# A change to a kernel

A Trainium2 kernel in Tile for eight cores. Each change is traced through the code before it is run; then its result is given, and at the end why.

## The inputs

From the reference program:

~~~python
D_MODEL = 2048
BATCH = 1
SEQ = 256
DEPTH = 1
HEAD_DIM = 128
ROPE_THETA = 10000.0
Q_BLOCK = 128
NEG_INF = -1e30
FOX_HEADS = 6
NSA_HEADS = 4
CMP_LEN = 32
CMP_STRIDE = 16
CMP_HIDDEN = 256
SLC_LEN = 64
SLC_TOPN = 16
WIN = 512
SLC_FORCE = 1e4
DSA_HEADS = 6
DSA_KV_RANK = 256
IDX_HEADS = 16
IDX_DIM = 64
IDX_TOPK_MAX = 256
D_FF = ((8 * D_MODEL + 3 * 256 - 1) // (3 * 256)) * 256
PLE_DIM = 256
ALPHA = (2 * DEPTH) ** 0.25
BETA = (8 * DEPTH) ** -0.25
IN_COLS = sum(w for _, w in SPLITS)
kernel_name = 'hybrid_fox_nsa_dsa_deepnorm'
_drawn_inputs = setup_float32
def setup_float32(seed: int = 0) -> dict:
    key = jax.random.key(0)
    ks = jax.random.split(key, 24)
    L, D = DEPTH, D_MODEL
    cw = CMP_LEN * HEAD_DIM
    def nrm(k, shape, s):
        return jax.random.normal(k, shape, jnp.float32) * s
    return {
        'x': nrm(ks[0], (BATCH, SEQ, D), 1.0),
        'p': nrm(ks[1], (DEPTH, BATCH, SEQ, PLE_DIM), 1.0),
        'w_in': nrm(ks[2], (L, D, IN_COLS), D ** -0.5),
        'fox_f_bias': 3.0 + nrm(ks[3], (L, FOX_HEADS), 0.5),
        'nsa_pe_k': nrm(ks[4], (L, CMP_LEN, HEAD_DIM), 0.1),
        'nsa_pe_v': nrm(ks[5], (L, CMP_LEN, HEAD_DIM), 0.1),
        'nsa_cmp_k1': nrm(ks[6], (L, cw, CMP_HIDDEN), cw ** -0.5),
        'nsa_cmp_k2': nrm(ks[7], (L, CMP_HIDDEN, HEAD_DIM), CMP_HIDDEN ** -0.5),
        'nsa_cmp_v1': nrm(ks[8], (L, cw, CMP_HIDDEN), cw ** -0.5),
        'nsa_cmp_v2': nrm(ks[9], (L, CMP_HIDDEN, HEAD_DIM), CMP_HIDDEN ** -0.5),
        'dsa_kv_norm': 1.0 + nrm(ks[10], (L, DSA_KV_RANK), 0.02),
        'dsa_kv_up': nrm(ks[11], (L, DSA_KV_RANK, 2 * HEAD_DIM), DSA_KV_RANK ** -0.5),
        'w_br_fox': nrm(ks[12], (L, FOX_HEADS * HEAD_DIM, D), (FOX_HEADS * HEAD_DIM) ** -0.5),
        'w_br_nsa': nrm(ks[13], (L, NSA_HEADS * HEAD_DIM, D), (NSA_HEADS * HEAD_DIM) ** -0.5),
        'w_br_dsa': nrm(ks[14], (L, DSA_HEADS * HEAD_DIM, D), (DSA_HEADS * HEAD_DIM) ** -0.5),
        'w_out': nrm(ks[15], (L, D, D), BETA * D ** -0.5),
        'ln1_g': 1.0 + nrm(ks[16], (L, D), 0.02),
        'ln1_b': nrm(ks[17], (L, D), 0.02),
        'w_ffn_in': nrm(ks[18], (L, D, 2 * D_FF), BETA * D ** -0.5),
        'w_ffn_out': nrm(ks[19], (L, D_FF, D), BETA * D_FF ** -0.5),
        'ln2_g': 1.0 + nrm(ks[20], (L, D), 0.02),
        'ln2_b': nrm(ks[21], (L, D), 0.02),
        'w_ple_in': nrm(ks[22], (L, PLE_DIM, D), BETA * PLE_DIM ** -0.5),
        'w_ple_gate': nrm(ks[23], (L, D, D), D ** -0.5),
    }
def setup_float32(seed=0):
    import zlib
    import numpy as np
    out = dict(_drawn_inputs(seed))
    spreads = {}
    factors = {'nsa_pe_k': 8.0,
     'nsa_pe_v': 7.818,
     'nsa_cmp_k1': 3.347,
     'nsa_cmp_k2': 3.238,
     'dsa_kv_norm': 8.0,
     'ln1_g': 8.341,
     'ln1_b': 8.123,
     'ln2_g': 8.657,
     'ln2_b': 8.327,
     'fox_f_bias': 3.867}
    for name, (base, spread) in spreads.items():
        noise = np.random.default_rng([zlib.crc32(name.encode()), seed]).standard_normal(out[name].shape)
        drawn = base * np.exp(spread * noise) if base else spread * noise
        out[name] = jnp.asarray(drawn.astype(out[name].dtype))
    for name, factor in factors.items():
        out[name] = (out[name] * factor).astype(out[name].dtype)
    return out
def setup_inputs():
    return {k: jnp.asarray(v).astype(jnp.bfloat16) for k, v in setup_float32(0).items()}
~~~

## The kernel

This version passes the check below. Parts that the changes do not touch are left out, as marked.

~~~python
import numpy as np
import ml_dtypes
import concourse.bass as bass
from concourse import mybir
BF = mybir.dt.bfloat16
F32 = mybir.dt.float32
I32 = mybir.dt.int32
ALU = mybir.AluOpType
ACT = mybir.ActivationFunctionType
AX = mybir.AxisListType
ALL8 = ("core_a", "core_b", "hbm")
NEG = -1e30
ALPHA = 2.0 ** 0.25
S = 256
# ... lines 15 to 28 left out
def _rope(pos, dim):
# ... lines 30 to 34 left out
    cc = np.concatenate([c, c] * reps, 0)
    ss = np.concatenate([-s, s] * reps, 0)
    return cc.astype(np.float32), ss.astype(np.float32)
def _consts():
# ... lines 39 to 54 left out
    for i in range(2):
        L = np.zeros((128, 96), np.float32)
# ... lines 57 to 66 left out
    put("rep4", R4)
    put("rep3", R4[:, :96].copy())
    L = np.zeros((128, 128), np.float32)
    for m in range(128):
        b, o = divmod(m, 64)
        L[b * 64 + (o + 32) % 64, m] = 1
    put("perm64", L)
    L = np.zeros((128, 256), np.float32)
    for m in range(128):
# ... lines 76 to 87 stand in the diff
    for r in range(8):
        qp = 32 * r + np.arange(32)
        kp = np.arange(256)
        core[r, :32, :256] = np.where(kp[None, :] <= qp[:, None], 0.0, NEG)
        ce = np.arange(15) * 16 + 31
        m = np.where(ce[None, :] <= qp[:, None], 0.0, NEG)
# ... lines 94 to 103 left out
    g[:, 512:527], g[:, 527:542] = _rope(np.arange(15) * 16 + 31, 128)
    cf = np.zeros((8, 128, 129), np.float32)
    for r in range(8):
        qp = 32 * r + np.arange(32)
        cf[r, :, 0:32], cf[r, :, 32:64] = _rope(qp, 128)
        cf[r, :, 64:96], cf[r, :, 96:128] = _rope(qp, 64)
        cf[r, :, 128] = np.tile((qp >= 31).astype(np.float32), 4)
    return bf.astype(ml_dtypes.bfloat16), off, core.astype(ml_dtypes.bfloat16), f, cf, g.astype(ml_dtypes.bfloat16)
SLOTS = np.array([
    [4626 + 128 * 0, 768, 0, 1536],
    [4626 + 128 * 1, 1024, 256, 1664],
    [4626 + 128 * 2, 1280, 512, 1792],
# ... lines 116 to 123 stand in the diff
    out = outs[0]
    pid = nc.sync.partition_id()
    vpid = nc.vector.partition_id()
    cb, off, ccb, cf, ccf, cg = _consts()
    d_cb = nc.inline_tensor(cb, name="c_bf")
    d_ccb = nc.inline_tensor(ccb, name="c_corebf")
    d_cf = nc.inline_tensor(cf, name="c_f32")
    d_cg = nc.inline_tensor(cg, name="c_rope")
    d_ccf = nc.inline_tensor(ccf, name="c_coref32")
    d_slots = nc.inline_tensor(SLOTS, name="c_slots")
    V, A, T, G, SP = nc.vector, nc.scalar, nc.tensor, nc.gpsimd, nc.sync
    with tc.sbuf_pool(name="sb", bufs=1) as sb, tc.psum_pool(name="ps", bufs=8) as ps:
        def sbt(shape, dt, name, tag=None):
            return sb.tile(shape, dt, name=name, tag=tag or name)
        def pst(shape, dt, name):
            return ps.tile(shape, dt, name=name, tag="b")
        bufE = sbt([128, 4128], BF, "bufE")
        e2 = bufE[:, 0:4096].rearrange("p (r j t) -> p r j t", r=8, j=2)
        xT = sbt([128, 16, 256], BF, "xT")
        iq = sbt([128, 8, 32], F32, "iq")
        hs = sbt([64, 8, 15], BF, "hs")
        v1 = sbt([128, 8, 2, 128], BF, "v1")
        q1 = sbt([128, 8, 2, 32], BF, "q1")
        bufA = sbt([128, 4096], BF, "bufA")
        bufB = sbt([128, 4096], BF, "bufB")
        oF = bufA[:, 0:1536].rearrange("p (r h q) -> p r h q", r=8, h=6)
        oN = bufA[:, 1536:2560].rearrange("p (r h q) -> p r h q", r=8, h=4)
        oD = bufA[:, 2560:4096].rearrange("p (r h q) -> p r h q", r=8, h=6)
# ... lines 152 to 157 left out
        shared = [t[:] for t in (bufE, iq, hs, v1, q1, bufA, bufB, xT, *st)]
        chain = []
        def load(out, in_, depth=3, eng=None, after=None):
            i = (eng or SP).dma_start(out=out, in_=in_)
            if after is not None:
                tc.add_manual_dep(i.ins, after.ins.name, mybir.DependencyInfo(mybir.DependencyClass.Sync, mybir.DependencyReason.DATA), reason="load after send")
            if depth:
                if len(chain) >= depth:
                    tc.add_manual_dep(i.ins, chain[-depth].ins.name, mybir.DependencyInfo(mybir.DependencyClass.Sync, mybir.DependencyReason.DATA), reason="load throttle")
                chain.append(i)
            return i
# ... lines 169 to 180 stand in the diff
        wg = [sbt([128, 16, 256], BF, f"wg{b}") for b in range(3)]
        ccbt = sbt([128, 336], BF, "ccbt")
        ccft = sbt([128, 129], F32, "ccft")
        pe = sbt([64, 128], BF, "pe")
        w1 = sbt([128, 2, 32, 32], BF, "w1")
# ... lines 186 to 192 stand in the diff
        pt = sbt([128, 2, 256], BF, "pt")
        wpi = sbt([128, 2, 256], BF, "wpi")
        wfi = sbt([128, 16, 2, FF], BF, "wfi")
        ET = mybir.EngineType
        MS = tc.manual_schedule(engines={ET.PE, ET.DVE, ET.Activation, ET.SP, ET.Pool})
        with tc.collective(replica_groups=[list(range(8))], shared_outs=shared, sems=22) as cc, MS:
            sems = list(cc.sems)
            def bcast(sem, dst, src, repeat=None, rearrange=None):
                kw = dict(repeat=repeat) if repeat else dict(rearrange=rearrange)
                return cc.remote_dma_broadcast_einops(dst, src, remote_sem=sem, **kw)
            def C(name, p=128):
                o, n = off[name]
                return cbt[0:p, o:o + n]
            PERM64 = cfx[:, 0:128]
            DUP = cfx[:, 128:256]
            PDUP = cfx[:, 256:384]
            ISEL = cfx[:, 384:416]
            A.dma_start(out=xt[:, :, 0:512], in_=xv[:, :, 0:512])
            SP.dma_start(out=cbt[:, 0:128], in_=d_cb[:, 0:128])
# ... lines 212 to 225 stand in the diff
            mrhs = sbt([128, 256], BF, "mrhs")
            drhs = sbt([128, 256], BF, "drhs")
            one6 = sbt([6, 256], F32, "one6")
            eps6 = sbt([128, 2], F32, "eps6")
            G.memset(eps6[:, 0:1], 1e-6)
            G.memset(eps6[:, 1:2], 1e-5)
            G.memset(drhs[:], 0.0)
# ... lines 233 to 239 stand in the diff
                wup = pst([128, 256], F32, "wup")
                for _ in range(n):
                    T.matmul(wup[:], zero[:, 0:128], zero[:], start=True, stop=True)
            warm(6)
            for c in range(4):
                pp = pst([128, 4, 256], BF, "pp")
                for k in range(4):
                    for t in range(2):
                        kt = c * 4 + k
                        T.transpose(pp[:, k, t * 128:(t + 1) * 128], xt[:, t, kt * 128:(kt + 1) * 128], C("ident"))
                V.tensor_copy(xT[:, c * 4:c * 4 + 2, :], pp[:, 0:2])
                A.copy(xT[:, c * 4 + 2:c * 4 + 4, :], pp[:, 2:4])
                warm(3)
            def proj(w, m=128):
                zp = pst([m, 256], F32, "zp")
                for kt in range(16):
                    T.matmul(zp[:], w(kt), xT[:, kt, :], start=(kt == 0), stop=(kt == 15))
                return zp
            th = sbt([128, 3, 2, 2, 128], BF, "th")
            def gate(b, m):
                zp = proj(lambda kt: wg[b][:, kt, m * 128:(m + 1) * 128])
# ... lines 261 to 378 stand in the diff
                    V.max(m8[:], scw[:])
                    yield
# ... lines 381 to 384 left out
                V.tensor_tensor(drhs[0:32, :], scw[:], ccbt[0:32, 0:256], ALU.add)
                yield
            tk_it = topk()
# ... lines 388 to 398 stand in the diff
            A.copy(pes[:].rearrange("p a b -> p (a b)"), pep[:])
            ssp = pst([128, 2], F32, "ssp")
            for t in range(2):
                for k in range(2):
# ... lines 403 to 428 stand in the diff
            V.reciprocal(rr[:, 1], rr[:, 0])
# ... lines 430 to 463 stand in the diff
            tk()
            V.tensor_tensor(qr[:], qt[:, 0], qt[:, 1], ALU.add)
            raw = sbt([128, 2, 2, 16, 16], BF, "raw")
            for kv in range(2):
# ... lines 468 to 499 stand in the diff
                return nm
            def sexp(sc, nm, P, n, name):
                pe_ = sbt([P, n, 256], BF, name + "p")
                sm = sbt([P, n], F32, name + "sm")
                for i in range(n):
                    A.activation(pe_[:, i, :], sc[:, i, :], ACT.Exp, bias=nm[:, i:i + 1], accum_out=sm[:, i:i + 1])
                return pe_, sm
            def snorm(pe_, sm, n):
                for i in range(n):
                    V.tensor_scalar(pe_[:, i, :], pe_[:, i, :], sm[:, i:i + 1], None, ALU.mult)
            def strans(pe_, P, n, name, ev):
                tp = pst([128, n, 2, P], BF, name + "tp")
                for i in range(n):
                    for kt in range(2):
                        T.transpose(tp[:, i, kt, :], pe_[:, i, kt * 128:(kt + 1) * 128], C("ident", P)[:, 0:P])
                pT = sbt([128, n, 2, P], BF, name + "pT")
# ... lines 516 to 570 stand in the diff
                for kt in range(2):
# ... lines 572 to 577 stand in the diff
                T.matmul(kcp[:], w2[0:32, r, :], hs[0:32, r, :], start=(r == 0), stop=(r == 7))
            vcp = pst([15, 128], F32, "vcp")
            for r in range(8):
                T.matmul(vcp[:], hs[32:64, r, :], w2[32:64, r, :], start=(r == 0), stop=(r == 7), tile_position=(32, 0))
# ... lines 582 to 584 left out
            A.activation(vc[:], vcp[:], ACT.Copy, scale=0.5)
            kcr = pst([128, 15], F32, "kcr")
            T.matmul(kcr[:], C("perm128"), kcs[:], start=True, stop=True)
            kct = sbt([128, 2, 15], F32, "kct")
            V.tensor_tensor(kct[:, 0, :], kcs[:], cgt[:, 512:527], ALU.mult)
            V.tensor_tensor(kct[:, 1, :], kcr[:], cgt[:, 527:542], ALU.mult)
            kcc = sbt([128, 15], BF, "kcc")
            V.tensor_tensor(kcc[:], kct[:, 0, :], kct[:, 1, :], ALU.add)
# ... lines 593 to 599 stand in the diff
            csm = sbt([128, 1], F32, "csm")
            A.activation(cpe[:], csc[:], ACT.Exp, bias=cnm[:], accum_out=csm[:])
            V.reciprocal(csm[:], csm[:])
            V.tensor_scalar(cpe[:], cpe[:], csm[:], gsg[:, 0:1], ALU.mult, ALU.mult)
            ctp = pst([15, 128], BF, "ctp")
            T.transpose(ctp[:], cpe[:], C("ident"))
# ... lines 606 to 608 left out
            for i in range(2):
                for kt in range(2):
                    T.matmul(on[:], vsw[:, i, kt, :], pTn[:, i, kt, :], start=(i == 0 and kt == 0), stop=False)
            T.matmul(on[:], vc[:], cpT[:], start=False, stop=True)
            oN_ev = V.tensor_copy(oT[:, 6:10, :].rearrange("p h q -> p (h q)"), on[:])
# ... lines 614 to 621 stand in the diff
            wo = sbt([128, 16, 256], BF, "wo", tag="WA")
# ... lines 623 to 628 stand in the diff
                    for k in range(0, 16, step):
                        load(wfi[:, k:k + step, ab, lo:hi], wfiv[:, k:k + step, bass.ds(pid * FF + ab * 5632 + lo, hi - lo)], after=oN_ev if (lo, ab, k) == (0, 0, 0) else None)
# ... lines 631 to 634 left out
            G.memset(wfC[64:128, 1, :], 0.0)
            for k in range(6):
                n = 128 if k < 5 else 64
                for hh in range(2):
                    load(wfo[k][0:n, hh * 1024:hh * 1024 + 1024], ins["w_ffn_out"][0, k * 128:k * 128 + n, hh * 1024:hh * 1024 + 1024])
            wpg = sbt([128, 16, 256], BF, "wpg", tag="wg0")
            wpgv = ins["w_ple_gate"][0].rearrange("(k p) c -> p k c", p=128)
            for i in range(4):
                load(wpg[:, 4 * i:4 * i + 4], wpgv[:, 4 * i:4 * i + 4])
            lnp_ = pst([128, 64], BF, "lnp_")
            T.transpose(lnp_[:], lnr[:], C("ident", 64)[:, 0:64])
            lnc = sbt([128, 4, 16], BF, "lnc")
            A.copy(lnc[:].rearrange("p a b -> p (a b)"), lnp_[:])
            lno = sbt([128, 4, 2], F32, "lno")
            V.tensor_copy(lno[:], lnc[:, :, bass.ds(vpid * 2, 2)])
            cc.wait_inc(sems[5], i_d, acquire=[oD])
            cc.wait_inc(sems[6], i_f, acquire=[oF])
            cc.wait_inc(sems[7], i_n, acquire=[oN])
            mx = sbt([128, 2, 2, 128], F32, "mx", tag="iqt")
            mt_ = sbt([128, 2, 2, 128], F32, "mt_")
# ... lines 655 to 668 stand in the diff
                        i_m[a] = bcast(sems[8 + a], mall[a], mb[:, a], repeat="R p m t -> S p R m t")
            xop = pst([128, 2, 256], BF, "xop")
            for m in range(2):
                for t in range(2):
                    T.transpose(xop[:, m, t * 128:(t + 1) * 128], xo[:, t, m * 128:(m + 1) * 128], C("ident"))
            ax = sbt([128, 2, 2, 128], F32, "ax", tag="raw")
            for a in range(2):
                A.activation(ax[:, a].rearrange("p m (r i) -> p m r i", i=16), xop[:].rearrange("p m (r a i) -> p m r a i", a=2, i=16)[:, :, :, a, :], ACT.Copy, scale=ALPHA)
            ptp = pst([128, 2, 256], BF, "ptp")
            for m in range(2):
                for t in range(2):
                    T.transpose(ptp[:, m, t * 128:(t + 1) * 128], pt[:, t, m * 128:(m + 1) * 128], C("ident"))
# ... lines 681 to 689 left out
            for a in range(2):
                cc.wait_inc(sems[8 + a], i_m[a], acquire=[mall[a]])
# ... lines 692 to 694 left out
            def ln_send(h, gi, a, dst, sem, ext, nm, defer=False):
# ... lines 696 to 702 left out
                i1 = bcast(sems[sem], dst, hsd[:, :, 0:n], repeat="R p m t -> S p R m t")
# ... lines 704 to 706 left out
            def ln_stat_send(h, a, sem, nm):
# ... lines 708 to 714 left out
                return bcast(sems[sem + 2], st[nm][:], ss[:], repeat="R p f -> S (R p) f")
# ... lines 716 to 732 left out
            def ln1_stats(a):
                cc.wait_inc(sems[12 + a], i_l[a][1], acquire=[st[a][:]])
# ... lines 735 to 794 left out
            def ffn_out(a):
# ... lines 796 to 802 left out
                return bcast(sems[14 + a], rs[a], fsd[:, a].rearrange("p (s j) t -> p s j t", j=2), rearrange="R p S j t -> S p R j t")
# ... lines 804 to 813 left out
            def ln2(a):
                cc.wait_inc(sems[14 + a], i_r[a], acquire=[rs[a]])
# ... lines 816 to 821 left out
                i_2[a][0] = bcast(sems[16 + a], h2all[a], hsd[:, :, 0:128], repeat="R p m t -> S p R m t")
# ... lines 823 to 850 left out
            def ln2_stats2(a):
                cc.wait_inc(sems[18 + a], i_2[a][1], acquire=[st[2 + a][:]])
# ... lines 853 to 874 left out
            def ple_mm(a):
                cc.wait_inc(sems[16 + a], i_2[a][0], acquire=[h2all[a]])
# ... lines 877 to 879 left out
            def ple_out(a):
# ... lines 881 to 884 left out
                return bcast(sems[20 + a], oal[a], osd[:, a], repeat="R p c -> S p R c")
            ov = out[0].rearrange("(r a i) d -> a r i d", a=2, i=16)
            def emit_out(a, inc):
                cc.wait_inc(sems[20 + a], inc, acquire=[oal[a]])
                SP.dma_start(out=ov[a], in_=oal[a].rearrange("p r c -> p (r c)"))
            i_r = [None, None]
            for a in range(2):
                cc.wait_inc(sems[10 + a], i_l[a][0], acquire=[hall[a]])
# ... lines 893 to 948 left out
~~~

## The check

Each version is built for the chip and then run in the instruction-level simulator with its race detector on. The run must end, and the outputs must be finite and agree with the reference within bounds. A version can fail by a data race, a semaphore race, a deadlock, NaN or inf, wrong values, a read of memory that it has not written, or a refusal by the build. The simulator fills memory that was never written with NaN and refuses most reads of bytes that still belong to an earlier tile. Tile gives a tile its slot at its first write; tiles of one tag take their slots in the order in which the code first writes them, while other ready work may be reordered; a deadlock over slots is found when the kernel is built.

## Change 1, to the kernel above

~~~diff
--- before.py
+++ after.py
@@ -76,12 +76,14 @@
         L[m % 64, m] = 1
         L[(m % 64 + 32) % 64, 128 + m] = 1
     put("dups", L)
-    L = np.zeros((128, 32 + 16), np.float32)
+    L = np.zeros((128, 32 + 28), np.float32)
     for gg in range(4):
         for q in range(32):
             L[32 * gg + q, q] = 1.0 / 32.0
         for t in range(4):
             L[64 + 2 * (4 * (t % 2) + gg) + t // 2, 32 + 4 * gg + t] = 1
+    for j in range(12):
+        L[102 + j, 48 + j] = 1
     put("isel", L)
     bf = bf[:, :pos]
     core = np.zeros((8, 128, 256 + 16 + 64), np.float32)
@@ -116,8 +118,8 @@
     [4626 + 128 * 3, 2822, 3602, 1920],
     [4626 + 128 * 4, 4370, 3858, 2048],
     [4626 + 128 * 5, 3078, 4114, 2176],
-    [4626 + 128 * 6, 3334, 2310, 2304],
-    [4626 + 128 * 7, 3334, 2566, 3590],
+    [4626 + 128 * 6, 3334, 2310, 2176],
+    [4626 + 128 * 7, 3334, 2566, 2176],
 ], np.int32)
 def kernel(tc, ins, outs):
     nc = tc.nc
@@ -169,12 +171,12 @@
         cbt = sbt([128, cb.shape[1]], BF, "cbt")
         cft = sbt([128, cf.shape[1]], F32, "cft")
         cgt = sbt([128, cg.shape[1]], BF, "cgt")
-        cfx = sbt([128, 432], F32, "cfx")
+        cfx = sbt([128, 444], F32, "cfx")
         flx = sbt([128, 2, 96], F32, "flx")
         xt = sbt([128, 2, D], BF, "xt", tag="xtok")
         xv = ins["x"][0].rearrange("(t p) d -> p t d", p=128)
         win = ins["w_in"][0].rearrange("(k p) c -> p k c", p=128)
-        wik = sbt([128, 16, 80], BF, "wik")
+        wik = sbt([128, 16, 114], BF, "wik")
         wiq = sbt([128, 2, 16, 128], BF, "wiq", tag="WC")
         wp2 = sbt([128, 16, 256], BF, "wp2", tag="WB")
         wp1 = sbt([128, 16, 256], BF, "wp1", tag="WA")
@@ -186,7 +188,7 @@
         w2 = sbt([64, 8, 128], BF, "w2")
         kvg = sbt([128, 2], BF, "kvg")
         kup = sbt([128, 2, 256], BF, "kup")
-        fb = sbt([6, 1], BF, "fb")
+        fb = sbt([102, 1], BF, "fb")
         lnr = sbt([64, 128], BF, "lnr")
         lgb = sbt([128, 2, 256], BF, "lgb")
         xo = sbt([128, 2, 256], BF, "xo")
@@ -212,14 +214,20 @@
             SP.dma_start(out=xt[:, :, 512:1024], in_=xv[:, :, 512:1024])
             A.dma_start(out=xt[:, :, 1024:1536], in_=xv[:, :, 1024:1536])
             A.dma_start(out=xt[:, :, 1536:2048], in_=xv[:, :, 1536:2048])
-            A.dma_start(out=wik[:], in_=win[:, :, 5650:5730])
-            A.dma_start(out=cbt[:, 128:], in_=d_cb[:, 128:])
-            col = [SP.value_load(d_slots[bass.ds(pid, 1), j:j + 1], min_val=0, max_val=11874 - 256) for j in range(4)]
+            def slot(j):
+                return SP.value_load(d_slots[bass.ds(pid, 1), j:j + 1], min_val=0, max_val=11874 - 256)
+            col = [slot(0)]
             for h in range(2):
                 load(wiq[:, 0, 8 * h:8 * h + 8], win[:, 8 * h:8 * h + 8, bass.ds(col[0], 128)], 0)
+            SP.dma_start(out=wik[:, :, 0:80], in_=win[:, :, 5650:5730])
+            SP.dma_start(out=wik[:, :, 96:102], in_=win[:, :, 2304:2310])
+            SP.dma_start(out=wik[:, :, 102:114], in_=win[:, :, 3590:3602])
+            SP.dma_start(out=cbt[:, 128:], in_=d_cb[:, 128:])
+            G.memset(wik[:, :, 80:96], 0.0)
+            col.append(slot(1))
             for h in range(2):
                 load(wp2[:, 8 * h:8 * h + 8], win[:, 8 * h:8 * h + 8, bass.ds(col[1], 256)], 0)
-            load(cft[:], d_cf[:, :], 0)
+            col += [slot(2), slot(3)]
             zero = sbt([128, 256], BF, "zero")
             G.memset(zero[:], 0.0)
             frhs = sbt([128, 256], F32, "frhs")
@@ -233,7 +241,7 @@
             G.memset(mrhs[:], 0.0)
             G.memset(one6[:], 1.0)
             o_, _ = off["perm64"]
-            G.tensor_copy(cfx[:], cbt[:, o_:o_ + 432])
+            G.tensor_copy(cfx[:], cbt[:, o_:o_ + 444])
             o_, _ = off["foxL0"]
             G.tensor_copy(flx[:].rearrange("p a b -> p (a b)"), cbt[:, o_:o_ + 192])
             def warm(n):
@@ -261,118 +269,136 @@
                 for a in range(2):
                     A.activation(th[:, b, a, m, :].rearrange("p (r i) -> p r i", i=16), zp[:].rearrange("p (r a i) -> p r a i", a=2, i=16)[:, :, a, :], ACT.Tanh, scale=0.5)
             SC = 128.0 ** -0.5
-            zkp = proj(lambda kt: wik[:, kt, :], 80)
-            zik = sbt([80, 256], F32, "zik")
-            V.tensor_copy(zik[:], zkp[:])
-            ziq = sbt([80, 32], F32, "ziq")
-            V.tensor_copy(ziq[64:80, :], zik[64:80, bass.ds(vpid * 32, 32)])
             zp = proj(lambda kt: wiq[:, 0, kt, :])
             zs0 = sbt([128, 8, 32], F32, "zs0")
             zs0_ev = A.copy(zs0[:].rearrange("p s f -> p (s f)"), zp[:])
             i_iq = bcast(sems[0], iq[:], zs0[:], rearrange="R p S f -> S p R f")
             load(ccft[:], d_ccf[bass.ds(pid, 1)].rearrange("o p c -> (o p) c"), 0, after=zs0_ev)
             load(ccbt[:], d_ccb[bass.ds(pid, 1)].rearrange("o p c -> (o p) c"), 0)
-            for h in range(4):
-                load(wp1[:, 4 * h:4 * h + 4], win[:, 4 * h:4 * h + 4, bass.ds(col[2], 256)])
+            load(cft[:], d_cf[:, :], 0)
+            load(fb[96:102, :], ins["fox_f_bias"][0].unsqueeze(1), 0)
             load(pe[0:32, :], ins["nsa_pe_k"][0], 0)
             load(pe[32:64, :], ins["nsa_pe_v"][0], 0)
             load(kvg[:], ins["dsa_kv_norm"][0].rearrange("(k p) -> p k", p=128), 0)
             load(kup[:], ins["dsa_kv_up"][0].rearrange("(k p) c -> p k c", p=128), 0)
+            for h in range(4):
+                load(wp1[:, 4 * h:4 * h + 4], win[:, 4 * h:4 * h + 4, bass.ds(col[2], 256)])
             load(cgt[:], d_cg[:, :], 0)
             for h in range(2):
                 load(wiq[:, 1, 8 * h:8 * h + 8], win[:, 8 * h:8 * h + 8, bass.ds(col[3], 128)])
-            load(fb[:], ins["fox_f_bias"][0].unsqueeze(1), 0)
             def load_wg(b):
                 for h in range(4):
                     load(wg[b][:, 4 * h:4 * h + 4], win[:, 4 * h:4 * h + 4, bass.ds(5730 + b * 2048 + pid * 256, 256)])
-            load_wg(0)
             load(w1[:, 0], ins["nsa_cmp_k1"][0].rearrange("(l d) j -> d l j", d=128))
             load(w1[:, 1], ins["nsa_cmp_v1"][0].rearrange("(l d) j -> d l j", d=128))
             load(w2[0:32], ins["nsa_cmp_k2"][0].rearrange("(r p) d -> p r d", p=32), 0)
             load(w2[32:64], ins["nsa_cmp_v2"][0].rearrange("(r p) d -> p r d", p=32), 0)
+            load_wg(0)
+            load_wg(2)
             load_wg(1)
-            load_wg(2)
-            for i, n in enumerate(["ln1_g", "ln1_b", "ln2_g", "ln2_b"]):
-                load(lnr[16 * i:16 * i + 16, :], ins[n][0].rearrange("(k p) -> k p", p=128), 0)
-            load(xo[:], xv[:, :, bass.ds(pid * 256, 256)], 0)
-            load(pt[:], ins["p"][0, 0].rearrange("(t p) c -> p t c", p=128), 0)
-            load(wpi[:], ins["w_ple_in"][0].rearrange("(k p) c -> p k c", p=128), 0)
-            for i, n in enumerate(["ln2_g", "ln2_b"]):
-                load(lgb[:, i, :], ins[n][:, bass.ds(pid * 256, 256)].broadcast_to([128, 256]), 0)
-            fbf = sbt([6, 2], F32, "fbf")
+            def late_small():
+                for i, n in enumerate(["ln1_g", "ln1_b", "ln2_g", "ln2_b"]):
+                    load(lnr[16 * i:16 * i + 16, :], ins[n][0].rearrange("(k p) -> k p", p=128), 0)
+                load(xo[:], xv[:, :, bass.ds(pid * 256, 256)], 0)
+                load(pt[:], ins["p"][0, 0].rearrange("(t p) c -> p t c", p=128), 0)
+                load(wpi[:], ins["w_ple_in"][0].rearrange("(k p) c -> p k c", p=128), 0)
+                for i, n in enumerate(["ln2_g", "ln2_b"]):
+                    load(lgb[:, i, :], ins[n][:, bass.ds(pid * 256, 256)].broadcast_to([128, 256]), 0)
+            fbf = sbt([102, 2], F32, "fbf")
             kvgf = sbt([128, 2], F32, "kvgf")
             kupg = sbt([128, 2, 256], BF, "kupg")
             dgf = sbt([128, 2, 128], F32, "dgf", tag="zik")
             onesF = sbt([128, 128], F32, "onesF")
             G.memset(onesF[:], 1.0)
+            zkp = proj(lambda kt: wik[:, kt, :], 114)
+            zik = sbt([114, 256], F32, "zikx", tag="one6")
+            V.tensor_copy(zik[:], zkp[:])
+            ziq = sbt([114, 32], F32, "ziq")
+            V.tensor_copy(ziq[64:114, :], zik[64:114, bass.ds(vpid * 32, 32)])
             ikp = pst([128, 2, 256], F32, "ikp")
             T.matmul(ikp[:, 0, :], DUP[0:64], zik[0:64, :], start=True, stop=True)
             T.matmul(ikp[:, 1, :], PDUP[0:64], zik[0:64, :], start=True, stop=True)
-            gw = pst([128, 4], F32, "gw")
+            gw = pst([128, 7], F32, "gw")
             for hh in range(4):
-                T.matmul(gw[32 * hh:32 * hh + 32, :], ziq[64:80, :], cfx[64:80, 416 + 4 * hh:420 + 4 * hh], start=True, stop=True, tile_position=(64, 32 * hh))
+                T.matmul(gw[32 * hh:32 * hh + 32, 0:4], ziq[64:80, :], cfx[64:80, 416 + 4 * hh:420 + 4 * hh], start=True, stop=True, tile_position=(64, 32 * hh))
+            for hh in range(4):
+                T.matmul(gw[32 * hh:32 * hh + 32, 4:7], ziq[96:114, :], cfx[96:114, 432 + 3 * hh:435 + 3 * hh], start=True, stop=True, tile_position=(96, 32 * hh))
+            gws = sbt([128, 4], F32, "gws")
+            V.tensor_copy(gws[:], gw[:, 0:4])
+            gsg = sbt([128, 3], F32, "gsg")
+            A.activation(gsg[:], gw[:, 4:7], ACT.Tanh, scale=0.5)
+            zk = sbt([128, 2, 256], BF, "zk")
+            i_k = 0
+            zp = proj(lambda kt: wp2[:, kt, 0:128])
+            V.tensor_copy(zk[:, 0], zp[:])
+            i_k += bcast(sems[1], e2[:, :, 0, :], zk[:, 0], repeat="R p f -> S p R f")
+            iqp = pst([128, 8, 32], F32, "iqp")
             scr = sbt([128, 2048], F32, "scr", tag="xtok")
             ikt = scr[:, 1536:2048].rearrange("p (a b) -> p a b", a=2)
             V.tensor_tensor(ikt[:, 0, :], ikp[:, 0, :], cft[:, 0:256], ALU.mult)
             V.tensor_tensor(ikt[:, 1, :], ikp[:, 1, :], cft[:, 256:512], ALU.mult)
             ikr = sbt([128, 256], F32, "ikr")
-            V.tensor_tensor(ikr[:], ikt[:, 0, :], ikt[:, 1, :], ALU.add)
-            gws = sbt([128, 4], F32, "gws")
-            V.tensor_copy(gws[:], gw[:])
-            zk = sbt([128, 2, 256], BF, "zk")
-            i_k = 0
-            zp = proj(lambda kt: wp2[:, kt, 0:128])
-            A.copy(zk[:, 0], zp[:])
-            i_k += bcast(sems[1], e2[:, :, 0, :], zk[:, 0], repeat="R p f -> S p R f")
             zp = proj(lambda kt: wp2[:, kt, 128:256])
             A.copy(zk[:, 1], zp[:])
             i_k += bcast(sems[1], e2[:, :, 1, :], zk[:, 1], repeat="R p f -> S p R f")
             cc.wait_inc(sems[0], i_iq, acquire=[iq[:]])
-            iqp = pst([128, 8, 32], F32, "iqp")
             T.matmul(iqp[:], PERM64, iq[:], start=True, stop=True)
             iqt = sbt([128, 2, 8, 32], F32, "iqt")
             V.tensor_tensor(iqt[:, 0], iq[:], ccft[:, 64:96].unsqueeze(1).broadcast_to([128, 8, 32]), ALU.mult)
+            V.tensor_tensor(ikr[:], ikt[:, 0, :], ikt[:, 1, :], ALU.add)
             V.tensor_tensor(iqt[:, 1], iqp[:], ccft[:, 96:128].unsqueeze(1).broadcast_to([128, 8, 32]), ALU.mult)
+            V.tensor_scalar(gsg[:], gsg[:], 0.5, 0.5, ALU.mult, ALU.add)
             iqr = sbt([128, 8, 32], F32, "iqr")
             V.tensor_tensor(iqr[:], iqt[:, 0], iqt[:, 1], ALU.add)
+            V.tensor_tensor(gsg[:, 0:1], gsg[:, 0:1], ccft[:, 128:129], ALU.mult)
+            G.tensor_copy(fbf[96:102, 0:1], fb[96:102])
+            G.tensor_scalar(fbf[96:102, 1:2], fb[96:102], -1.0, None, ALU.mult)
             G.tensor_copy(mrhs[0:32, :], ccbt[0:32, 0:256])
             G.tensor_copy(frhs[0:32, :], ccbt[0:32, 0:256])
-            G.tensor_copy(fbf[:, 0:1], fb[:])
-            G.tensor_scalar(fbf[:, 1:2], fb[:], -1.0, None, ALU.mult)
             G.tensor_copy(kvgf[:], kvg[:])
             for k in range(2):
                 G.tensor_scalar(kupg[:, k], kup[:, k], kvgf[:, k:k + 1], None, ALU.mult)
+            fa = sbt([102, 2, 256], F32, "fa")
+            f6 = slice(96, 102)
+            A.activation(fa[f6, 0], zik[f6, :], ACT.Abs, bias=fbf[f6, 0:1])
+            A.activation(fa[f6, 1], zik[f6, :], ACT.Relu, scale=-1.0, bias=fbf[f6, 1:2])
+            A.activation(fa[f6, 0], fa[f6, 0], ACT.Exp, scale=-1.0)
             zq = sbt([128, 2, 8, 32], BF, "zq")
             i_q = 0
             def qproj(j):
                 zp = proj(lambda kt: wp1[:, kt, j * 128:(j + 1) * 128])
                 A.activation(zq[:, j].rearrange("p s f -> p (s f)"), zp[:], ACT.Copy, scale=SC)
                 return bcast(sems[2], q1[:, :, j, :], zq[:, j], rearrange="R p S f -> S p R f")
-            i_q += qproj(0)
             isc = scr[:, 0:1024].rearrange("p (t k) -> p t k", t=4)
-            for hf in range(2):
-                ip = pst([128, 2, 256], F32, "ip")
+            ips = [pst([128, 2, 256], F32, f"ip{hf}") for hf in range(2)]
+            def iscore(hf):
                 lo = 64 * hf
                 for u in range(2):
-                    T.matmul(ip[:, u, :], iqr[lo:lo + 64, 4 * u:4 * u + 4, :], ikr[lo:lo + 64, :], start=True, stop=True, tile_position=(lo, 0))
+                    T.matmul(ips[hf][:, u, :], iqr[lo:lo + 64, 4 * u:4 * u + 4, :], ikr[lo:lo + 64, :], start=True, stop=True, tile_position=(lo, 0))
                 for u in range(2):
                     t = 2 * hf + u
-                    V.tensor_scalar(isc[:, t, :], ip[:, u, :], 0.0, gws[:, t:t + 1], ALU.max, ALU.mult)
-            cc.wait_inc(sems[1], i_k, acquire=[e2])
-            krp2 = pst([128, 2, 256], F32, "krp2")
-            T.matmul(krp2[:], C("perm128"), e2[:, 5:7, 0, :], start=True, stop=True)
-            kdp = pst([128, 256], F32, "kdp")
-            for k in range(2):
-                T.matmul(kdp[:], kupg[:, k, 0:128], e2[:, 4, k, :], start=(k == 0), stop=(k == 1))
-            kds = sbt([128, 256], BF, "kds")
-            A.copy(kds[:], kdp[:])
-            sq = sbt([128, 2, 256], BF, "sq")
-            A.activation(sq[:], e2[:, 4], ACT.Square)
+                    V.tensor_scalar(isc[:, t, :], ips[hf][:, u, :], 0.0, gws[:, t:t + 1], ALU.max, ALU.mult)
+            for hf in range(2):
+                iscore(hf)
+            i_q += qproj(0)
+            A.activation(fa[f6, 0], fa[f6, 0], ACT.Ln, bias=1.0)
             scp = pst([32, 256], F32, "scp")
             for t in range(4):
                 T.matmul(scp[:], ISEL, isc[:, t, :], start=(t == 0), stop=(t == 3))
             scw = sbt([32, 256], F32, "scw")
             V.tensor_tensor(scw[:], scp[:], ccbt[0:32, 0:256], ALU.add)
+            cc.wait_inc(sems[1], i_k, acquire=[e2])
+            kt1 = scr[:, 0:1024].rearrange("p (c a b) -> p c a b", c=2, a=2)
+            kt0 = scr[:, 1024:1536].rearrange("p (a b) -> p a b", a=2)
+            kdp = pst([128, 256], F32, "kdp")
+            for k in range(2):
+                T.matmul(kdp[:], kupg[:, k, 0:128], e2[:, 4, k, :], start=(k == 0), stop=(k == 1))
+            krp2 = pst([128, 2, 256], F32, "krp2")
+            T.matmul(krp2[:], C("perm128"), e2[:, 5:7, 0, :], start=True, stop=True)
+            kds = sbt([128, 256], BF, "kds")
+            A.copy(kds[:], kdp[:])
+            sq = sbt([128, 2, 256], BF, "sq")
+            A.activation(sq[:], e2[:, 4], ACT.Square)
             def topk():
                 m8 = sbt([32, 8], F32, "m8")
                 for _ in range(8):
@@ -388,11 +414,10 @@
             def tk(n=1):
                 for _ in range(n):
                     next(tk_it, None)
+            i_q += qproj(1)
+            G.tensor_tensor(kt1[:, 0], e2[:, 5:7, 0, :], cgt[:, 0:256].unsqueeze(1).broadcast_to([128, 2, 256]), ALU.mult)
             krp = pst([128, 256], F32, "krp")
             T.matmul(krp[:], C("perm128"), kds[:], start=True, stop=True)
-            zp1 = proj(lambda kt: wp1[:, kt, 128:256])
-            A.activation(zq[:, 1].rearrange("p s f -> p (s f)"), zp1[:], ACT.Copy, scale=SC)
-            i_q += bcast(sems[2], q1[:, :, 1, :], zq[:, 1], rearrange="R p S f -> S p R f")
             pep = pst([128, 64], BF, "pep")
             T.transpose(pep[:], pe[:], C("ident", 64)[:, 0:64])
             pes = sbt([128, 2, 32], BF, "pes")
@@ -403,26 +428,24 @@
                     T.matmul(ssp[:, t:t + 1], sq[:, k, t * 128:(t + 1) * 128], C("ones")[:, 0:1], start=(k == 0), stop=(k == 1))
             rr = sbt([128, 2, 2], F32, "rr2")
             A.activation(rr[:, 0], ssp[:], ACT.Sqrt, bias=eps6[:, 0:1], scale=1.0 / 256.0)
-            zv = sbt([128, 2, 128], BF, "zv")
-            zpv = pst([128, 2, 128], F32, "zpv")
+            vdp = pst([128, 2, 128], F32, "vdp")
             for t in range(2):
-                for kt in range(16):
-                    T.matmul(zpv[:, t, :], xT[:, kt, t * 128:(t + 1) * 128], wiq[:, 1, kt, :], start=(kt == 0), stop=(kt == 15))
-            A.copy(zv[:], zpv[:])
-            i_v = bcast(sems[3], v1[:], zv[:], repeat="R p t f -> S p R t f")
-            kt1 = scr[:, 0:1024].rearrange("p (c a b) -> p c a b", c=2, a=2)
-            kt0 = scr[:, 1024:1536].rearrange("p (a b) -> p a b", a=2)
+                for k in range(2):
+                    T.matmul(vdp[:, t, :], e2[:, 4, k, t * 128:(t + 1) * 128], kupg[:, k, 128:256], start=(k == 0), stop=(k == 1))
+            vsp = pst([128, 2, 2, 128], BF, "vsp")
+            for i in range(2):
+                for kt in range(2):
+                    T.transpose(vsp[:, i, kt, :], e2[:, 5 + i, 1, kt * 128:(kt + 1) * 128], C("ident"))
+            tk(2)
+            V.tensor_tensor(fa[f6, 1], fa[f6, 1], fa[f6, 0], ALU.add)
             tk()
-            V.tensor_tensor(kt1[:, 0], e2[:, 5:7, 0, :], cgt[:, 0:256].unsqueeze(1).broadcast_to([128, 2, 256]), ALU.mult)
-            tk()
-            V.tensor_tensor(kt1[:, 1], krp2[:], cgt[:, 256:512].unsqueeze(1).broadcast_to([128, 2, 256]), ALU.mult)
+            V.tensor_tensor_scan(frhs[32:38, :], C("ones")[f6, 0:1].broadcast_to([6, 256]), fa[f6, 1], 0.0, ALU.mult, ALU.add)
             tk()
             V.tensor_tensor(kt0[:, 0, :], kdp[:], cgt[:, 0:256], ALU.mult)
             tk()
+            V.tensor_tensor(kt1[:, 1], krp2[:], cgt[:, 256:512].unsqueeze(1).broadcast_to([128, 2, 256]), ALU.mult)
+            tk(2)
             V.tensor_tensor(kt0[:, 1, :], krp[:], cgt[:, 256:512], ALU.mult)
-            tk()
-            ksw = sbt([128, 2, 256], BF, "ksw")
-            V.tensor_tensor(ksw[:], kt1[:, 0], kt1[:, 1], ALU.add)
             tk()
             V.tensor_tensor(kt0[:, 0, :], kt0[:, 0, :], kt0[:, 1, :], ALU.add)
             tk()
@@ -430,34 +453,38 @@
             tk()
             for t in range(2):
                 V.tensor_scalar(dgf[:, t], C("ident"), rr[:, 1, t:t + 1], None, ALU.mult)
-            tk()
-            vdp = pst([128, 2, 128], F32, "vdp")
+            zv = sbt([128, 2, 128], BF, "zv")
+            zpv = pst([128, 2, 128], F32, "zpv")
             for t in range(2):
-                for k in range(2):
-                    T.matmul(vdp[:, t, :], e2[:, 4, k, t * 128:(t + 1) * 128], kupg[:, k, 128:256], start=(k == 0), stop=(k == 1))
-            gate(0, 0)
+                for kt in range(16):
+                    T.matmul(zpv[:, t, :], xT[:, kt, t * 128:(t + 1) * 128], wiq[:, 1, kt, :], start=(kt == 0), stop=(kt == 15))
+            A.copy(zv[:], zpv[:])
+            ksw = sbt([128, 2, 256], BF, "ksw")
+            G.tensor_tensor(ksw[:], kt1[:, 0], kt1[:, 1], ALU.add)
+            i_v = bcast(sems[3], v1[:], zv[:], repeat="R p t f -> S p R t f")
             vd = sbt([128, 2, 128], BF, "vd")
             for t in range(2):
                 A.activation(vd[:, t], vdp[:, t], ACT.Copy, scale=rr[:, 1, t:t + 1])
             rb = pst([128, 2, 128], F32, "rb")
             for t in range(2):
                 T.matmul(rb[:, t, :], onesF[:], dgf[:, t], start=True, stop=True)
-            vsp = pst([128, 2, 2, 128], BF, "vsp")
-            for i in range(2):
-                for kt in range(2):
-                    T.transpose(vsp[:, i, kt, :], e2[:, 5 + i, 1, kt * 128:(kt + 1) * 128], C("ident"))
             vsw = sbt([128, 2, 2, 128], BF, "vsw")
             A.copy(vsw[:], vsp[:])
             cc.wait_inc(sems[2], i_q, acquire=[q1[:]])
             qrp = pst([128, 10, 32], F32, "qrp")
             q1r = q1[:, 3:8].rearrange("p r j q -> p (r j) q")
             T.matmul(qrp[:], C("perm128"), q1r, start=True, stop=True)
+            qt = sbt([128, 2, 10, 32], F32, "qt")
+            G.tensor_tensor(qt[:, 0], q1r, ccft[:, 0:32].unsqueeze(1).broadcast_to([128, 10, 32]), ALU.mult)
+            fs_ = pst([96, 2, 256], F32, "fsc")
+            for i in range(2):
+                for g in range(3):
+                    h = 3 * i + g
+                    T.matmul(fs_[32 * g:32 * g + 32, i, :], q1[:, h // 2, h % 2, :], e2[:, h // 2, h % 2, :], start=True, stop=True, tile_position=(0, 32 * g), skip_group_check=True)
+                T.matmul(fs_[:, i, :], flx[0:38, i, :], frhs[0:38, :], start=False, stop=True, skip_group_check=True)
             kdr = sbt([128, 256], BF, "kdr")
-            tk()
+            tk(2)
             V.tensor_tensor(kdr[:].rearrange("p (t k) -> p t k", t=2), kt0[:, 0, :].rearrange("p (t k) -> p t k", t=2), rb[:], ALU.mult)
-            qt = sbt([128, 2, 10, 32], F32, "qt")
-            tk()
-            V.tensor_tensor(qt[:, 0], q1r, ccft[:, 0:32].unsqueeze(1).broadcast_to([128, 10, 32]), ALU.mult)
             tk()
             V.tensor_tensor(qt[:, 1], qrp[:], ccft[:, 32:64].unsqueeze(1).broadcast_to([128, 10, 32]), ALU.mult)
             qr = sbt([128, 10, 32], BF, "qr")
@@ -468,32 +495,6 @@
                 for hf in range(2):
                     G.tensor_tensor(raw[:, kv, hf], e2[:, 3, kv, :].rearrange("p (c o) -> p c o", o=16),
                                     pes[:, kv, hf * 16:(hf + 1) * 16].unsqueeze(1).broadcast_to([128, 16, 16]), ALU.add)
-            cc.wait_inc(sems[3], i_v, acquire=[v1[:]])
-            gate(0, 1)
-            ns_ = pst([128, 2, 256], F32, "nsc")
-            for i in range(2):
-                T.matmul(ns_[:, i, :], C("rep4"), mrhs[:], start=True, stop=False)
-                T.matmul(ns_[:, i, :], qr[:, 6:10, :], ksw[:, i, :], start=False, stop=True)
-            ftp = pst([6, 256], BF, "ftp")
-            for t in range(2):
-                T.transpose(ftp[:, 128 * t:128 * t + 128], v1[:, 6, t, 0:6], C("ident"))
-            gg = pst([128, 3], F32, "gg")
-            for hh in range(4):
-                for t in range(2):
-                    T.matmul(gg[32 * hh:32 * hh + 32, :], ccbt[:, 272 + 32 * t:304 + 32 * t], v1[:, 7, t, 3 * hh:3 * hh + 3], start=(t == 0), stop=(t == 1), tile_position=(0, 32 * hh))
-            gsg = sbt([128, 3], F32, "gsg")
-            A.activation(gsg[:], gg[:], ACT.Tanh, scale=0.5)
-            fa = sbt([6, 2, 256], F32, "fa")
-            A.activation(fa[:, 0], ftp[:], ACT.Abs, bias=fbf[:, 0:1])
-            A.activation(fa[:, 1], ftp[:], ACT.Relu, scale=-1.0, bias=fbf[:, 1:2])
-            A.activation(fa[:, 0], fa[:, 0], ACT.Exp, scale=-1.0)
-            A.activation(fa[:, 0], fa[:, 0], ACT.Ln, bias=1.0)
-            hp_ = pst([64, 15], F32, "hidp")
-            for kv in range(2):
-                for l in range(32):
-                    hf = l // 16
-                    T.matmul(hp_[32 * kv:32 * kv + 32, :], w1[:, kv, l, :], raw[:, kv, hf, hf:hf + 15, l % 16],
-                             start=(l == 0), stop=(l == 31), tile_position=(0, 32 * kv))
             def smax(sc, P, n, name):
                 nm = sbt([P, n], F32, name + "nm")
                 V.tensor_reduce(nm[:], sc[:], AX.X, ALU.max, negate=True)
@@ -516,55 +517,49 @@
                 ev(pT[:], tp[:])
                 return pT
             tk()
+            nmF = smax(fs_, 96, 2, "fx")
+            pF, smF = sexp(fs_, nmF, 96, 2, "fx")
+            ns_ = pst([128, 2, 256], F32, "nsc")
+            for i in range(2):
+                T.matmul(ns_[:, i, :], C("rep4"), mrhs[:], start=True, stop=False)
+                T.matmul(ns_[:, i, :], qr[:, 6:10, :], ksw[:, i, :], start=False, stop=True)
+            tk()
             nmN = smax(ns_, 128, 2, "ns")
-            tk()
             pN, smN = sexp(ns_, nmN, 128, 2, "ns")
             tk(20)
-            V.tensor_tensor(fa[:, 1], fa[:, 1], fa[:, 0], ALU.add)
-            V.tensor_tensor_scan(frhs[32:38, :], C("ones", 6)[:, 0:1].broadcast_to([6, 256]), fa[:, 1], 0.0, ALU.mult, ALU.add)
-            gate(1, 0)
+            hp_ = pst([64, 15], F32, "hidp")
+            for kv in range(2):
+                for l in range(32):
+                    hf = l // 16
+                    T.matmul(hp_[32 * kv:32 * kv + 32, :], w1[:, kv, l, :], raw[:, kv, hf, hf:hf + 15, l % 16],
+                             start=(l == 0), stop=(l == 31), tile_position=(0, 32 * kv))
             ds_ = pst([96, 2, 256], F32, "dsc")
             for i in range(2):
                 T.matmul(ds_[:, i, :], C("rep3"), drhs[:], start=True, stop=False)
                 T.matmul(ds_[:, i, :], qr[:, 3 * i:3 * i + 3, :], kdr[:], start=False, stop=True)
+            hx = sbt([64, 4, 15], F32, "hx")
+            A.copy(hx[:, 0], hp_[:])
+            V.reciprocal(smF[:], smF[:])
+            V.tensor_tensor(hx[:, 1], hx[:, 0], hx[:, 0], ALU.mult)
+            snorm(pF, smF, 2)
+            V.tensor_scalar(hx[:, 1], hx[:, 1], 0.044715, 1.0, ALU.mult, ALU.add)
+            V.reciprocal(smN[:], smN[:])
+            V.tensor_tensor(hx[:, 1], hx[:, 1], hx[:, 0], ALU.mult)
+            A.activation(hx[:, 2], hx[:, 1], ACT.Tanh, scale=0.7978845608028654)
+            V.tensor_tensor(smN[:], smN[:], gsg[:, 1:3], ALU.mult)
             nmD = smax(ds_, 96, 2, "ds")
             pD, smD = sexp(ds_, nmD, 96, 2, "ds")
-            fs_ = pst([96, 2, 256], F32, "fsc")
-            for i in range(2):
-                for g in range(3):
-                    h = 3 * i + g
-                    T.matmul(fs_[32 * g:32 * g + 32, i, :], q1[:, h // 2, h % 2, :], e2[:, h // 2, h % 2, :], start=True, stop=True, tile_position=(0, 32 * g), skip_group_check=True)
-                T.matmul(fs_[:, i, :], flx[0:38, i, :], frhs[0:38, :], start=False, stop=True, skip_group_check=True)
-            nmF = smax(fs_, 96, 2, "fx")
-            pF, smF = sexp(fs_, nmF, 96, 2, "fx")
-            hx = sbt([64, 4, 15], F32, "hx")
-            A.copy(hx[:, 0], hp_[:])
-            V.tensor_scalar(gsg[:], gsg[:], 0.5, 0.5, ALU.mult, ALU.add)
-            V.reciprocal(smN[:], smN[:])
-            V.tensor_tensor(hx[:, 1], hx[:, 0], hx[:, 0], ALU.mult)
-            V.tensor_tensor(gsg[:, 0:1], gsg[:, 0:1], ccft[:, 128:129], ALU.mult)
-            V.tensor_tensor(smN[:], smN[:], gsg[:, 1:3], ALU.mult)
-            V.tensor_scalar(hx[:, 1], hx[:, 1], 0.044715, 1.0, ALU.mult, ALU.add)
-            snorm(pN, smN, 2)
-            V.tensor_tensor(hx[:, 1], hx[:, 1], hx[:, 0], ALU.mult)
-            A.activation(hx[:, 2], hx[:, 1], ACT.Tanh, scale=0.7978845608028654)
-            V.reciprocal(smD[:], smD[:])
-            snorm(pD, smD, 2)
             hsnd = sbt([64, 15], BF, "hsnd")
             V.scalar_tensor_tensor(hsnd[:], hx[:, 2], 1.0, hx[:, 0], ALU.add, ALU.mult)
             i_h = bcast(sems[4], hs[:], hsnd[:], repeat="R p f -> S p R f")
-            V.reciprocal(smF[:], smF[:])
-            snorm(pF, smF, 2)
-            pTd = strans(pD, 96, 2, "ds", V.tensor_copy)
+            snorm(pN, smN, 2)
+            pTf = strans(pF, 96, 2, "fx", A.copy)
             pTn = strans(pN, 128, 2, "ns", A.copy)
-            pTf = strans(pF, 96, 2, "fx", A.copy)
+            gate(0, 0)
+            V.reciprocal(smD[:], smD[:])
+            snorm(pD, smD, 2)
             oT = sbt([128, 16, 32], BF, "oT")
-            od = pst([128, 2, 96], F32, "od")
-            for i in range(2):
-                for kt in range(2):
-                    T.matmul(od[:, i, :], vd[:, kt, :], pTd[:, i, kt, :], start=(kt == 0), stop=(kt == 1))
-            A.copy(oT[:, 10:16, :].rearrange("p h q -> p (h q)"), od[:].rearrange("p a b -> p (a b)"))
-            i_d = bcast(sems[5], oD, oT[:, 10:16, :], repeat="R p h q -> S p R h q")
+            cc.wait_inc(sems[3], i_v, acquire=[v1[:]])
             of = pst([128, 6, 32], F32, "of")
             for h in range(6):
                 i, g = divmod(h, 3)
@@ -572,6 +567,13 @@
                     T.matmul(of[:, h, :], v1[:, h, kt, :], pTf[:, i, kt, 32 * g:32 * g + 32], start=(kt == 0), stop=(kt == 1))
             V.tensor_copy(oT[:, 0:6, :], of[:])
             i_f = bcast(sems[6], oF, oT[:, 0:6, :], repeat="R p h q -> S p R h q")
+            pTd = strans(pD, 96, 2, "ds", V.tensor_copy)
+            od = pst([128, 2, 96], F32, "od")
+            for i in range(2):
+                for kt in range(2):
+                    T.matmul(od[:, i, :], vd[:, kt, :], pTd[:, i, kt, :], start=(kt == 0), stop=(kt == 1))
+            V.tensor_copy(oT[:, 10:16, :].rearrange("p h q -> p (h q)"), od[:].rearrange("p a b -> p (a b)"))
+            i_d = bcast(sems[5], oD, oT[:, 10:16, :], repeat="R p h q -> S p R h q")
             cc.wait_inc(sems[4], i_h, acquire=[hs[:]])
             kcp = pst([128, 15], F32, "kcp")
             for r in range(8):
@@ -593,7 +595,7 @@
             csc = pst([128, 15], F32, "csc")
             T.matmul(csc[:], C("rep4"), ccbt[:, 256:271], start=True, stop=False)
             T.matmul(csc[:], qr[:, 6:10, :], kcc[:], start=False, stop=True)
-            gate(1, 1)
+            gate(0, 1)
             cnm = sbt([128, 1], F32, "cnm")
             V.tensor_reduce(cnm[:], csc[:], AX.X, ALU.max, negate=True)
             cpe = sbt([128, 15], BF, "cpe")
@@ -614,8 +616,10 @@
             i_n = bcast(sems[7], oN, oT[:, 6:10, :], repeat="R p h q -> S p R h q")
             gate(2, 0)
             gate(2, 1)
+            gate(1, 0)
+            gate(1, 1)
             wbr = sbt([128, 16, 256], BF, "wbr", tag="WB")
-            for n, o, cnt in [("w_br_dsa", 10, 6), ("w_br_fox", 0, 6), ("w_br_nsa", 6, 4)]:
+            for n, o, cnt in [("w_br_fox", 0, 6), ("w_br_dsa", 10, 6), ("w_br_nsa", 6, 4)]:
                 v = ins[n][0].rearrange("(h p) c -> p h c", p=128)
                 for h in range(0, cnt, cnt // 2):
                     load(wbr[:, o + h:o + h + cnt // 2], v[:, h:h + cnt // 2])
@@ -623,6 +627,7 @@
             wov = ins["w_out"][0].rearrange("(k p) c -> p k c", p=128)
             for i in range(4):
                 load(wo[:, 4 * i:4 * i + 4], wov[:, 4 * i:4 * i + 4])
+            late_small()
             wfiv = ins["w_ffn_in"][0].rearrange("(k p) c -> p k c", p=128)
             for lo, hi, step in ((0, 256, 4), (256, 704, 2)):
                 for ab in range(2):
@@ -655,14 +660,14 @@
             mb = sbt([128, 2, 2, 128], BF, "mb", tag="ksw")
             i_m = [0, 0]
             for a in range(2):
-                for b, o_, lo, cnt in ((2, oD, 10, 6), (0, oF, 0, 6), (1, oN, 6, 4)):
+                for b, o_, lo, cnt in ((0, oF, 0, 6), (2, oD, 10, 6), (1, oN, 6, 4)):
                     mp = pst([128, 2, 128], F32, "mp")
                     for m in range(2):
                         for h in range(cnt):
                             T.matmul(mp[:, m, :], wbr[:, lo + h, m * 128:(m + 1) * 128], o_[:, :, h, 16 * a:16 * a + 16], start=(h == 0), stop=(h == cnt - 1))
-                    dst = mx if b == 2 else mt_
+                    dst = mx if b == 0 else mt_
                     V.scalar_tensor_tensor(dst[:, a], th[:, b, a], 1.0, mp[:], ALU.add, ALU.mult)
-                    if b == 0:
+                    if b == 2:
                         V.tensor_tensor(mx[:, a], mx[:, a], mt_[:, a], ALU.add)
                     if b == 1:
                         V.tensor_tensor(mb[:, a], mx[:, a], mt_[:, a], ALU.add)
~~~

### Trace

1. Hunks in order.
- `isel` grows 48 to 60 columns, with rows 102..113 set.
- `SLOTS` rows 6 and 7 get 2176 as their fourth column.
- `cfx` becomes 444 wide, `wik` [128,16,114] and `fb` [102,1].
- Start-up loads move to SP, and `wik` is filled by three DMAs and one memset.
- `zkp` moves after `zs0` with m=114; `zik` takes tag `one6`, and `dgf` keeps tag `zik`.
- `gw` [128,7] is one PSUM bank with a second set of four matmuls.
- `fa` sits on partitions 96..101, and the scan moves earlier.
- `qproj`, `vdp`, `vsp`, `zpv` and `fs_` are reordered, and some tensor ops go to GpSimd.
- The wait on `sems[3]` moves down to `of`.
- Gates, `wbr` loads, `late_small` and the branch sum are reordered.

2. Constant indices. `cfx` copies from `off["perm64"]`: 128 + 256 + 60 = 444, matching the three consecutive `put` calls. Column 384+32 = 416 starts the old 16 columns and 416+16 = 432 the new 12. `L[102 + j, 48 + j]` lands at column 384+48+j = 432+j. For hh=0 the slice is 432:435, for hh=2 438:441, for hh=3 441:444, so the last ends exactly at the width. The allocated width of `bf` is in left-out lines.

3. Is every byte of `wik` written before `proj(..., 114)`? Columns 0:80, 96:102 and 102:114 come by DMA, and `G.memset(wik[:, :, 80:96], 0.0)` fills the gap. The sources 2304:2310 and 3590:3602 are the columns that old slots 6 and 7 carried; after them `of` reads only `v1[:, h]` with h from 0 to 5. Nothing printed still needs `v1` 6 or 7.

4. Partition starts. `ziq[64:114]` copies 50 partitions from 64 to 64. `fa`, `fbf`, `fb` and `zik` all use 96:102. In the scan both tensor inputs start in quadrant 3 (`C("ones")[f6, 0:1]` and `fa[f6, 1]`), so the two-quadrant hang that the Trainium skill describes for VectorE does not arise. The output goes to `frhs[32:38]`. `C("ones")` is already used with 128 rows in `ssp`.

5. Could `zik` meet old bytes through tag `one6`? `one6` has one printed access, a memset. `zik` is written whole, 114 by 256, before its reads; both are 1024 bytes per partition, and `dgf` keeps the other 1024-byte slot. The tile `wik` grows by 16*34*2 = 1088 bytes, `cfx` by 48 and `cbt` by 24. The total cannot be formed from the printed lines.

6. The two sets writing `gw`. The first is `T.matmul(gw[32 * hh:32 * hh + 32, 0:4], ziq[64:80, :], ..., tile_position=(64, 32 * hh))`; the second is `T.matmul(gw[32 * hh:32 * hh + 32, 4:7], ziq[96:114, :], ..., tile_position=(96, 32 * hh))`. Both have `start=True, stop=True`.
- Issue order: (64,0), (64,32), (64,64), (64,96), (96,0), (96,32), (96,64), (96,96).
- hh=0: row tile 64 writes partitions 0..31, columns 0..3; row tile 96 writes partitions 0..31, columns 4..6. Same bank, same quadrant, different rows of the array.
- hh=2: partitions 64..95, likewise. hh=3: partitions 96..127, with three small matmuls between the pair.
Do the accumulate bits hurt? The second `start` clears the quadrant's bits but not data, and no later matmul adds to `gw`. The values are harmless.

7. Does anything order these pairs? Both sets read `ziq` and `cfx`, which are ready together, and the bytes are disjoint. No instruction of another engine stands between the two loops, so no semaphore is needed there. The Trainium skill's PSUM page says that different row tiles may not access one PSUM bank at the same time, that software must synchronise them, and that two such writes of one tiling mode to one bank and quadrant raise the collision error at four or more columns per matmul. Its TensorE page says disjoint row groups run concurrently, and matmuls starting and ending in program order does not keep their writes apart in time. Does the earlier code have this pattern? It had one row tile, 64, in `gw`. `iscore` uses row tiles 0 and 64 but separate tiles `ips[0]` and `ips[1]`; `kcp` and `vcp` are separate too. In `fs_` the K=128 matmuls and the K=38 one share rows 0..37, so they are not disjoint row tiles. The new pair in `gw` is therefore the only printed place where disjoint row tiles share a bank, and it stays open.

8. Readers of `gw`: a VectorE copy of 0:4 and a ScalarE Tanh of 4:7, same bank. Tile serialises two engines on one bank within a tensor, which closes that pair.

9. PSUM slots, 8 of tag `b`. From `kdp` the first writes go: `kdp`, `krp2`, q1's `zp`, `krp`, `pep`, `ssp`, `vdp`, `vsp`, then `zpv`. The ninth needs a release. `pep` is copied by ScalarE before `zv`, and `kdp` is read by VectorE before the `dgf` ops; neither needs `zpv`. `rb` needs `dgf`, which follows the reads of `krp2` and `krp`. No cycle appears. `fs_` is then read by `smax` and `sexp` without needing a later bank.

10. Overlays of `scr`: `kt1[:, 0]` covers 0:512 and overwrites `isc`, read by the `scp` matmuls; same tile, so Tile holds the GpSimd write. `kt0` is 1024:1536 and `ikt` 1536:2048, disjoint. The new GpSimd ops (`kt1`, `ksw`, `qt`) take only SBUF operands.

11. `topk`: printed `tk` calls total 36 against 35 before, with `tk(20)` still ahead of the `ds_` matmuls, so `drhs` gets at least as many steps. `frhs[32:38]` is written by the scan in code ahead of `fs_`, and `frhs[0:32]` by GpSimd earlier.

12. Collective order. `i_v` is sent before the wait on `sems[3]`, which now stands before `of`, the only printed reader of `v1`. `i_h` is sent before that wait and before the one on `sems[4]`. `q1` is acquired before `qrp` and `fs_`; `e2` before `kdp`. Each semaphore keeps one wait, so counts are not mixed.

13. The tail: `mx` is written at b=0, `mt_` at b=2 with the add, then `mt_` at b=1. All six `gate` calls precede the mix. `late_small` uses depth 0 and fills `lnr`, `xo` and `pt` ahead of their transposes. `cft` now queues behind `zs0_ev`, which needs only `wiq` and `xT`; no loop.

14. Weighing: apart from the width of `bf` and the SBUF total, everything else closes on printed lines. The open fault is the shared bank of `gw`: row tiles 64 and 96 write the same quadrants with no ordering beyond the queue. The values would agree, so if it is met it would be as a PSUM bank conflict. What remains uncertain is whether the check treats two TensorE row tiles as unordered. The forecast is a data race at `gw`, with moderate confidence.

Verdict before the run: it fails with a data race (chance of passing: 45 in 100).

### Result

The version failed with a data race.

~~~text
concourse.bass_interp.WorkerRaceCondition: Worker process crashed during simulation: 1 (exit code 1), 2 (exit code 1), 3 (exit code 1), 4 (exit code 1), 5 (exit code 1), 6 (exit code 1), 7 (exit code 1), 8 (exit code 1)
Worker 1 raised bass_rust.PsumBankConflict: PSUM bank conflict (core 0): PE WRITE(gw_361) and the earlier PE WRITE(gw_361) both use PSUM bank 7, partitions 0-31, and nothing orders them: the earlier instruction is PE instruction #167 and engine PE is only synchronized with PE instructions through #164. PSUM collision: two Tensor Engine matmuls from different row tiles (stationary operands at SBUF partitions 64 and 96, tiling mode 32x32) write the same PSUM bank quadrant (partitions 0-31 and 0-31) without ordering. The PE array runs different row tiles of one tiling mode concurrently; on trn2 t [cut]
Prior Instruction I-362 :  PE Matmult wait:S[DVE_88]>=6 out=[dt.float32@gw_361_set:[[7, 32], [1, 4]]] in=[dt.float32@cfx_119_set+28832:[[444, 16], [1, 4]], dt.float32@ziq_356_set+2048:[[32, 16], [1, 32]]] start_tensor_calc=True stop_tensor_calc=True tile_size=(32, 32) tile_position=(64, 0)  layer=timed_kernel
Current Instruction I-366 :  PE Matmult out=[dt.float32@gw_361_set+4:[[7, 32], [1, 3]]] in=[dt.float32@cfx_119_set+43056:[[444, 18], [1, 3]], dt.float32@ziq_356_set+3072:[[32, 18], [1, 32]]] start_tensor_calc=True stop_tensor_calc=True tile_size=(32, 32) tile_position=(96, 0)  layer=timed_kernel
Prior Instruction Traceback:
File "kernel.py", line 323, in kernel
T.matmul(gw[32 * hh:32 * hh + 32, 0:4], ziq[64:80, :], cfx[64:80, 416 + 4 * hh:420 + 4 * hh], start=True, stop=True, tile_position=(64, 32 * hh))
~~~

## Trying a fix

Steps 6, 7 and 14 found it: `gw_361`, bank 7, partitions 0-31, I-362 from row tile 64 and I-366 from row tile 96. A repair must give each row tile its own PSUM tile. No other printed pair of disjoint row tiles shares one.

~~~diff
--- before.py
+++ after.py
@@ -319,13 +319,14 @@
             T.matmul(ikp[:, 0, :], DUP[0:64], zik[0:64, :], start=True, stop=True)
             T.matmul(ikp[:, 1, :], PDUP[0:64], zik[0:64, :], start=True, stop=True)
-            gw = pst([128, 7], F32, "gw")
+            gw = pst([128, 4], F32, "gw")
+            gb = pst([128, 3], F32, "gb")
             for hh in range(4):
                 T.matmul(gw[32 * hh:32 * hh + 32, 0:4], ziq[64:80, :], cfx[64:80, 416 + 4 * hh:420 + 4 * hh], start=True, stop=True, tile_position=(64, 32 * hh))
             for hh in range(4):
-                T.matmul(gw[32 * hh:32 * hh + 32, 4:7], ziq[96:114, :], cfx[96:114, 432 + 3 * hh:435 + 3 * hh], start=True, stop=True, tile_position=(96, 32 * hh))
+                T.matmul(gb[32 * hh:32 * hh + 32, :], ziq[96:114, :], cfx[96:114, 432 + 3 * hh:435 + 3 * hh], start=True, stop=True, tile_position=(96, 32 * hh))
             gws = sbt([128, 4], F32, "gws")
-            V.tensor_copy(gws[:], gw[:, 0:4])
+            V.tensor_copy(gws[:], gw[:])
             gsg = sbt([128, 3], F32, "gsg")
-            A.activation(gsg[:], gw[:, 4:7], ACT.Tanh, scale=0.5)
+            A.activation(gsg[:], gb[:], ACT.Tanh, scale=0.5)
             zk = sbt([128, 2, 256], BF, "zk")
             i_k = 0
~~~

Two live tiles hold different banks, and a reused bank waits for its reader, so the two row tiles no longer meet. The new risk is one more tile of tag `b` among 8 slots: `gw` is freed by the VectorE copy and `gb` by the Tanh, both ahead of later projections' evacuations, so no cycle is seen. The first race stopped the run early, so a fault in the reordered collectives or GpSimd operations may still be hidden. Chance of passing: 72 in 100.

The patched version passed the check.

The pass confirms that `gw` and `gb` remove the race and that no later fault which the check can report was hidden behind it; the patched version was not run on a chip. This cures the fault: the row tiles no longer share a bank. It costs one more slot of tag `b` and keeps the whole change. "A repair must give each row tile its own PSUM tile" is too strong: a wait between the two loops would order the writes as well.

## Why change 1 failed

The deciding rule is in the Trainium skill's PSUM page: different row tiles of one tiling mode may not write one bank and quadrant at the same time, and software has to order them. Disjoint columns do not help, and queue order is not enough.

Before the change, `gw` had one row tile, and the other gates were computed in a separate tile, `gg`.

On a chip. A chip could give an error or wrong sums: the page reports error 1004 at four or more columns per matmul and wrong sums at one or two. A pair of four and three columns is not covered, and this kernel was not run there.

The trace in hindsight. Steps 6 and 7 decided it: they list the eight tile positions and find no instruction of another engine between the loops. The result settles the doubt left in step 14, whether two TensorE row tiles count as unordered. Step 7's "so no semaphore is needed there" is false: there was no dependence on another engine to wait for, but with both row tiles in one bank the second loop needed a wait for the first. Step 14's "The values would agree" is false as a general claim: for such a collision the PSUM page reports error 1004 or wrong sums. Step 6's "The values are harmless" holds for the accumulate bits alone, for the same reason. Recounted and sound: width 444, the last slice 441:444, three matmuls between the pair, 36 against 35 `tk` steps, 1088 bytes for `wik`. Step 2 left the width of `bf` to left-out lines, and step 5 could not form the SBUF total; the pass of the patched version shows that both are sufficient.

To carry over. When a change adds small matmuls whose operands start at another partition group, check that no two row tiles of one tiling mode write the same PSUM bank quadrant without a wait or an explicit drain, even at disjoint columns of one tile.
